# A change to a kernel

A Trainium2 kernel in raw Bass. Each change is traced through the code before it is run; then its result is given, and at the end why.

## The inputs

From the reference program:

~~~python
D_MODEL = 1024
BATCH = 1
SEQ = 256
DEPTH = 2
N_MIXERS = 2
HEAD_DIM = 64
MEM_LEN = 256
MEM_HEADS = 4
MIX_HEADS = D_MODEL // HEAD_DIM - MEM_HEADS
SWA_Q_HEADS = MIX_HEADS
SWA_KV_HEADS = MIX_HEADS // 4
WINDOW = 128
BLOCK = 128
DIFF_HEADS = MIX_HEADS // 2
DIFF_V_DIM = 2 * HEAD_DIM
N_EXPERTS = 64
TOP_K = 8
N_GROUPS = 8
TOPK_GROUPS = 4
EXPERT_HIDDEN = D_MODEL // 4
SHARED_HIDDEN = D_MODEL // 4
ROUTED_SCALE = 2.5
MOE_BLOCK = 256
DN_ALPHA = (2.0 * DEPTH) ** 0.25
DN_BETA = (8.0 * DEPTH) ** -0.25
LN_EPS = 1e-5
NEG = -1e30
kernel_name = 'hybrid_swa_sink_diffattn_memxattn_moe_deepnorm'
_drawn_inputs = setup_inputs
def setup_inputs(seed: int = 0) -> dict:
    key = jax.random.key(seed)
    ks = jax.random.split(key, 24)
    D = D_MODEL
    n_a = (DEPTH + 1) // 2
    n_b = DEPTH // 2
    sd = D ** -0.5
    nrm = lambda k, shape, scale: jax.random.normal(k, shape, jnp.float32) * scale
    qa, kva = SWA_Q_HEADS * HEAD_DIM, SWA_KV_HEADS * HEAD_DIM
    qb, vb = DIFF_HEADS * 2 * HEAD_DIM, DIFF_HEADS * DIFF_V_DIM
    mq = MEM_HEADS * HEAD_DIM
    w_in_a = jnp.concatenate([nrm(ks[0], (n_a, D, qa + kva), sd),
                              nrm(ks[1], (n_a, D, kva), sd * DN_BETA),
                              nrm(ks[2], (n_a, D, mq), sd)], axis=-1)
    w_in_b = jnp.concatenate([nrm(ks[3], (n_b, D, 2 * qb), sd),
                              nrm(ks[4], (n_b, D, vb), sd * DN_BETA),
                              nrm(ks[5], (n_b, D, mq), sd)], axis=-1)
    w_mem_kv = jnp.concatenate([nrm(ks[6], (DEPTH, D, mq), sd),
                                nrm(ks[7], (DEPTH, D, mq), sd * DN_BETA)], axis=-1)
    return {
        'x': nrm(ks[8], (BATCH, SEQ, D), 1.0),
        'mem': nrm(ks[9], (BATCH, MEM_LEN, D), 1.0),
        'w_in_a': w_in_a,
        'sinks': nrm(ks[10], (n_a, SWA_Q_HEADS), 0.5),
        'w_in_b': w_in_b,
        'lambda_qk': nrm(ks[11], (n_b, 4, HEAD_DIM), 0.1),
        'subln_g': 1.0 + nrm(ks[12], (n_b, DIFF_V_DIM), 0.02),
        'w_mem_kv': w_mem_kv,
        'w_out': nrm(ks[13], (DEPTH, D, D), sd * DN_BETA),
        'ln_g': 1.0 + nrm(ks[14], (DEPTH, 2, D), 0.02),
        'ln_b': nrm(ks[15], (DEPTH, 2, D), 0.02),
        'w_router': nrm(ks[16], (DEPTH, D, N_EXPERTS), sd),
        'router_bias': nrm(ks[17], (DEPTH, N_EXPERTS), 0.01),
        'w_gate': nrm(ks[18], (DEPTH, N_EXPERTS, D, EXPERT_HIDDEN), sd),
        'w_up': nrm(ks[19], (DEPTH, N_EXPERTS, D, EXPERT_HIDDEN), sd),
        'w_down': nrm(ks[20], (DEPTH, N_EXPERTS, EXPERT_HIDDEN, D), EXPERT_HIDDEN ** -0.5 * DN_BETA),
        'w_shared_gate': nrm(ks[21], (DEPTH, D, SHARED_HIDDEN), sd),
        'w_shared_up': nrm(ks[22], (DEPTH, D, SHARED_HIDDEN), sd),
        'w_shared_down': nrm(ks[23], (DEPTH, SHARED_HIDDEN, D), SHARED_HIDDEN ** -0.5 * DN_BETA),
    }
def setup_inputs(seed=0):
    import zlib
    import numpy as np
    out = dict(_drawn_inputs(seed))
    spreads = {}
    factors = {'sinks': 2.99, 'subln_g': 3.894}
    for name, (base, spread) in spreads.items():
        noise = np.random.default_rng([zlib.crc32(name.encode()), seed]).standard_normal(out[name].shape)
        drawn = base * np.exp(spread * noise) if base else spread * noise
        out[name] = __import__('jax').numpy.asarray(drawn.astype(out[name].dtype))
    for name, factor in factors.items():
        out[name] = (out[name] * factor).astype(out[name].dtype)
    return out
~~~

## The kernel

This version passes the check below. Parts that the changes do not touch are left out, as marked.

~~~python
import math
from contextlib import ExitStack
import numpy as np
import concourse.bass as bass
# ... lines 5 to 10 stand in the diff
AX_X = mybir.AxisListType.X
P = 128
D = 1024
SEQ = 256
MEM = 256
HD = 64
DEPTH = 2
MEM_HEADS = 4
MIX_HEADS = D // HD - MEM_HEADS
KV_HEADS = MIX_HEADS // 4
DIFF_HEADS = MIX_HEADS // 2
NE = 64
NGROUP = 8
PER_GROUP = NE // NGROUP
TOPK_GROUPS = 4
HID = D // 4
# ... lines 27 to 31 left out
KT = D // P
TT = SEQ // P
FT = HID // P
SLOTS = 64
RING = 4
SLOT_F32 = 3 * KT * HID
# ... lines 38 to 43 stand in the diff
def alibi_slopes(n):
    def pow2(m):
        start = 2.0 ** (-8.0 / m)
# ... lines 47 to 53 left out
def build_trunk(nc, x_in, mem_in, w_in_a, sinks, w_in_b, lambda_qk, subln_g, w_mem_kv, w_out, ln_g, ln_b,
# ... lines 55 to 82 left out
    for l in range(DEPTH):
        first = 0 if l == 0 else len(pre[0])
        for k, it in enumerate(pre[l]):
            slot_of[it] = (first + k) % RING
    expert_slot0 = [len(pre[0]) % RING, (len(pre[0]) + len(pre[1])) % RING]
    assert NE % RING == 0
    with ExitStack() as ctx:
        def sb(name, shape, dt=F32):
            return ctx.enter_context(nc.sbuf_tensor(name, shape, dt))
        named = {}
        def sem(name):
            if name not in named:
                named[name] = ctx.enter_context(nc.semaphore(name))
            return named[name]
        ring = sb("ring", [P, RING, SLOT_F32])
        x = sb("x", [P, TT, D])
# ... lines 99 to 106 stand in the diff
        qmT = work[:, 4608:5120].rearrange("p (t n) -> p t n", n=SEQ)
        kmT = work[:, 5120:5632].rearrange("p (t n) -> p t n", n=MEM)
        vm = work[:, 5632:6144].rearrange("p (t n) -> p t n", n=MEM_HEADS * HD)
# ... lines 110 to 139 stand in the diff
        lower = sb("lower", [P, NGROUP, NGROUP])
        sinkrow = sb("sinkrow", [P, MIX_HEADS])
        biasrow = sb("biasrow", [P, DEPTH, NE])
# ... lines 143 to 148 left out
        mv = sb("mv", [P, TT, 2])
        std = sb("std", [P, TT, 1])
        rstd = sb("rstd", [P, TT, 1])
        hsq = sb("hsq", [P, 12])
        square = work[:, 8706:8834]
        hstd = sb("hstd", [P, 12])
        hrstd = sb("hrstd", [P, 12])
        wr = sb("wr", [P, DEPTH, KT, NE])
        rsc = sb("rsc", [P, TT, NE])
        aff = sb("aff", [P, TT, NE])
        sel = sb("sel", [P, TT, NE])
        top2 = sb("top2", [P, TT, NGROUP, 8])
        gsc = sb("gsc", [P, TT, NGROUP])
        cmp1 = sb("cmp1", [P, TT, NGROUP, NGROUP])
        cmp2 = sb("cmp2", [P, TT, NGROUP, NGROUP])
        grank = sb("grank", [P, TT, NGROUP])
# ... lines 165 to 171 stand in the diff
        gsum = sb("gsum", [P, TT])
        grec = sb("grec", [P, TT])
        rank = sb("rank", [P, TT, NE])
# ... lines 175 to 178 left out
        banks = [ctx.enter_context(nc.psum_tensor(f"bank{i}", [P, 512], F32)) for i in range(8)]
        def by_row_run(w):
            return w.rearrange("(p k) n -> p k n", k=KT)
        def item_loads(it):
            l, name = it
            s = ring[:, slot_of[it], :]
            if name == "memkv":
                return [(s[:, 0:KT * 512].rearrange("p (k n) -> p k n", k=KT), by_row_run(w_mem_kv[l]))]
            if name == "shared":
                return expert_loads(s, ws_gate[l], ws_up[l], ws_down[l])
            if name[:3] == "out":
                half = int(name[3])
                src = w_out[l].rearrange("(k p) n -> p k n", p=P)[:, :, half * 512:half * 512 + 512]
                return [(s[:, 0:KT * 512].rearrange("p (k n) -> p k n", k=KT), src)]
# ... lines 193 to 231 left out
        def _(sp):
            sp.dma_start(x[:], x_in[0].rearrange("(t p) d -> p t d", p=P)).then_inc(sem("x_in"), 16)
            def load(it):
                for dst, src in item_loads(it):
                    sp.dma_start(dst, src).then_inc(sem(f"landed_{it[1]}_{it[0]}"), 16)
            def expert(l, i, k, part):
# ... lines 238 to 240 left out
                for dst, src in expert_loads(ring[:, slot, :], *srcs)[2 * part:2 * part + 2]:
                    sp.dma_start(dst, src).then_inc(sem(("gate_up_landed", "down_landed")[part] + f"{k}_{l}"), 16)
# ... lines 243 to 250 left out
            for l in range(DEPTH):
                for k, it in enumerate(pre[l]):
                    if k >= RING:
                        filled(sp, last_group(pre[l][k - RING]))
                    elif l > 0:
                        sp.wait_ge(sem(f"down_done_{l - 1}"), extra * NE + (NE - RING + 2 * (k // 2) + 2))
# ... lines 257 to 276 left out
        def _(pool):
# ... lines 278 to 307 left out
            for l in range(DEPTH):
# ... lines 309 to 318 left out
                for j in range(len(jobs[l]) + 1):
                    if l == 0 and j + 2 < len(jobs[l]):
                        sink(j + 2)
                    if j >= 1:
# ... lines 323 to 328 left out
                        before_old = [m for m, q in enumerate(products[l]) if q <= old]
                        if s >= NBUF:
                            pool.wait_ge(sem("turning"), (0 if l == 0 else len(products[0])) + len(before_old))
# ... lines 332 to 349 stand in the diff
            def transposes(src, g0, normed, tiles=range(TT)):
                for n, (t, half) in enumerate([(t, half) for t in tiles for half in range(2)]):
                    bank_free(pe, g0 + n)
                    if normed and half == 0:
                        pe.wait_ge(sem("normed"), normed - 1 + t)
                    for k in range(4):
                        last = pe.transpose(banks[(g0 + n) % 4][:, k * P:(k + 1) * P],
                                            src[:, t, 4 * half + k:D:KT], ident[:])
                    last.then_inc(sem("group"), 1)
            def product(dst, pairs):
                for n, (a, b) in enumerate(pairs):
                    last = pe.matmul(dst, a, b, start=(n == 0), stop=(n == len(pairs) - 1))
                return last
            def chunks(w, c0, m, moving):
                return [(w[:, k, c0:c0 + m], moving[:, k, :]) for k in range(KT)]
            def rows(stationary, t, w, c0, n):
                return [(stationary[:, k, t * P:(t + 1) * P], w[:, k, c0:c0 + n]) for k in range(KT)]
            for l in range(DEPTH):
# ... lines 368 to 398 left out
                if l == 0:
                    w = item_view((0, "in1"), 640)
                    for n in range(2):
# ... lines 402 to 404 left out
                        product(banks[g % 4][0:m, 0:SEQ], chunks(w, n * 2 * HD, m, xT)).then_inc(sem("group"), 1)
# ... lines 406 to 494 left out
                for n in range(4):
                    t, half = n // 2, n % 2
# ... lines 497 to 502 left out
                    product(banks[g % 4][:], rows(mixT, t, item_view(it, 512), 0, 512)).then_inc(sem("group"), 1)
# ... lines 504 to 525 left out
                pe.wait_ge(sem("chosen"), l + 1)
                g = G[l, "rank"]
                bank_free(pe, g)
                bank = banks[g % 4]
                product(bank[:, 0:NE], [(before[:], chosen[:, 0, :])])
                product(bank[:, NE:2 * NE], [(ones[:], chosen[:, 0, :]), (before[:], chosen[:, 1, :])])
                product(bank[:, 2 * NE:3 * NE], [(ones[:], chosen[:, 0, :]), (ones[:], chosen[:, 1, :])])\
# ... lines 533 to 538 left out
                for n in range(4):
                    t, half = n // 2, n % 2
                    bank_free(pe, g + n)
                    last = product(banks[(g + n) % 4][:], [(hsT[:, f, t * P:(t + 1) * P], wd[:, f, half * 512:half * 512 + 512])
                                                           for f in range(FT)])
                    last.then_inc(sem("group"), 1)
                for n in range(4):
# ... lines 546 to 580 stand in the diff
                    pe.wait_ge(s_("h_ready"), U + 1)
                    for f in range(FT):
                        last = pe.transpose(banks[3][:, f * P:(f + 1) * P], hidrow[:, f:HID:FT], ident[:])
                    last.then_inc(s_("h_turned"), 1)
                def down(U, b, rs):
                    for e in range(2):
                        pe.wait_ge(s_(f"down_landed{2 * b + e}"), rs * 16 + 16)
                    pe.wait_ge(s_("hT_ready"), U + 2)
                    w = [expert_view((expert_slot0[l] + 2 * b + e) % RING)[1] for e in range(2)]
                    for half in range(2):
                        for f in range(FT):
                            for e in range(2):
                                last = pe.matmul(banks[4 + half][slots_of(e), :], hT[:, f, slots_of(e)],
                                                 w[e][:, f, half * 512:half * 512 + 512], start=(f == 0), stop=(f == FT - 1))
                        last.then_inc(s_("down_done"), 1)
                def scatter(U, b, quarters=range(4)):
                    pe.wait_ge(s_("y_parted"), 2 * U + 2)
# ... lines 598 to 628 stand in the diff
                    g = G[l, name] + n
                    if (l, name, readers[G[l, name]:g + 1]) not in begun:
                        return
# ... lines 632 to 636 left out
            def turned_rows(name, dst):
                for n, g in share(name):
                    t, half = n // 2, n % 2
                    copy(dst[:, 4 * half:4 * half + 4, t * P:(t + 1) * P], bank_of(g, 4, P)).then_inc(done, 1)
# ... lines 641 to 643 left out
            for n, g in share("memkv"):
                copy((kmT, vm)[n], bank_of(g, 2, 256)).then_inc(done, 1)
# ... lines 646 to 649 left out
            for n, g in share("k"):
                if l == 0:
                    for head in ((0, 1) if n == 0 else (2,)):
                        src = banks[g % 4][head % 2 * HD:(head % 2 + 1) * HD, 0:SEQ]
                        copy(kT[0:HD, head, :], src)
                        last = copy(kT[HD:2 * HD, head, :], src)
                    last.then_inc(done, 1)
                else:
                    copy(kT[:, 2 * n:2 * n + 2, :], bank_of(g, 2, SEQ)).then_inc(done, 1)
            for n, g in share("v"):
                if l == 0:
                    copy(v[:, :, 0:192], bank_of(g, 2, 192)).then_inc(done, 1)
                else:
                    copy(v[:, n // 2, n % 2 * 384:n % 2 * 384 + 384], banks[g % 4][:, 0:384]).then_inc(done, 1)
            for n, g in share("qm"):
                scaled(qmT, bank_of(g, 2, SEQ)).then_inc(done, 1)
        @block.scalar
        def _(act):
            read = sem("read_by_A")
# ... lines 669 to 675 stand in the diff
                act.activation(std[:, t, :], mv[:, t, 1:2], ACT.Sqrt, bias=eps[:]).then_inc(sem("std"), 1)
            def copy(dst, src):
                return act.activation(dst, src, ACT.Copy)
            def scaled(dst, src):
                return act.activation(dst, src, ACT.Copy, scale=SCALE)
            rows = [(lamrow[:], lambda_qk[0].rearrange("(o a) b -> o a b", o=1).broadcast_to([P, 4, HD])),
                    (sublnrow[:], subln_g.broadcast_to([P, 2 * HD])),
                    (sinkrow[:], sinks.broadcast_to([P, MIX_HEADS])),
                    (biasrow[:], router_bias.rearrange("(o a) b -> o a b", o=1).broadcast_to([P, DEPTH, NE]))]
            rows += [(wr[:, l], by_row_run(w_router[l])) for l in range(DEPTH)]
            assert len(rows) == ROWS
# ... lines 687 to 693 stand in the diff
                    act.wait_ge(sem("lam_sum"), 1)
                    act.activation(lamv[:, 2:4], lamv[:, 0:2], ACT.Exp).then_inc(sem("lam_exp"), 1)
                base = 0 if l == 0 else len(jobs[0])
# ... lines 697 to 739 left out
                if l == 1:
                    act.wait_ge(sem("headed"), pbase + len(products[l]))
                    act.activation(hstd[:], hsq[:], ACT.Sqrt, bias=eps[:], scale=1.0 / (2 * HD)).then_inc(sem("head_std"), 1)
                    g = G[l, "heads"] + 1
                    filled(act, g)
                    copy(mixT[:, 2:4, :], bank_of(g, 2, SEQ)).then_inc(read, 1)
                def turned_x(t, n):
                    g = G[l, f"xr{t}"] + n
                    filled(act, g)
                    copy(xT[:, 4 * n:4 * n + 4, t * P:(t + 1) * P], bank_of(g, 4, P)).then_inc(read, 1)
                norm_std(2 * l, 0)
                turned_x(0, 0)
                turned_x(0, 1)
# ... lines 753 to 761 stand in the diff
                g = G[l, "hid"]
                filled(act, g)
                act.activation(sgs, bank_of(g, FT, SEQ), ACT.Silu).then_inc(read, 1)
                def s_(name):
                    return sem(f"{name}_{l}")
                def silu(U):
                    act.wait_ge(s_("hidden"), U + 1)
                    act.activation(sg, banks[2][:, 0:HID], ACT.Silu).then_inc(s_("silu"), 1)
# ... lines 770 to 812 stand in the diff
            link_count = 0
            def link(ins):
                nonlocal link_count
                link_count += 1
                ins.then_inc(sem("dve_link"), 1)
                dve.wait_ge(sem("dve_link"), link_count)
            def copy(dst, src):
                return dve.tensor_copy(dst, src)
            def scaled(dst, src):
                return dve.tensor_scalar(dst, src, SCALE, None, ALU.mult)
            def statistics(src, t, half):
                return dve.bn_stats(stats[:, t, half, :], src[:, t, half * 512:half * 512 + 512])
            def norm(n, src, t):
# ... lines 826 to 836 stand in the diff
                if l == 0:
                    dve.wait_ge(sem("const"), CONSTS)
                    dve.wait_ge(sem("rows"), ROWS * 16)
                    link(dve.tensor_tensor(lamp[:], lamrow[:, 0:4:2, :], lamrow[:, 1:4:2, :], ALU.mult))
                    dve.tensor_reduce(lamv[:, 0:2], lamp[:], AX_X, ALU.add).then_inc(sem("lam_sum"), 1)
                    dve.wait_ge(sem("lam_exp"), 1)
                    dve.scalar_tensor_tensor(out=lamv[:, 4:5], in0=lamv[:, 3:4], scalar=-lam_init, in1=lamv[:, 2:3],
                                             op0=ALU.add, op1=ALU.subtract)
                    link(dve.tensor_scalar(sublnrow[:], sublnrow[:], 1.0 - lam_init, None, ALU.mult))
# ... lines 846 to 848 left out
                def bias(j):
# ... lines 850 to 854 left out
                    src, dst = score_bank(s)[:, 0:w], score[s % NBUF][:, 0:w]
                    if kind == "mem":
                        copy(dst, src).then_inc(sem("score_read"), 1)
                    else:
                        dve.scalar_tensor_tensor(out=dst, in0=negdist[l][:, (1 - n) * P:2 * P], scalar=slopes[l][h], in1=src,
                                                 op0=ALU.mult, op1=ALU.add).then_inc(sem("score_read"), 1)
                    dve.wait_ge(sem("score_read"), s + 1)
                    if kind == "self" and l == 0:
                        dve.wait_ge(sem("sink_set"), j + 1 - TT * MEM_HEADS)
                        dst = score[s % NBUF][:, 0:w + 1]
                    link(dve.tensor_reduce(rowmax[:, j:j + 1], dst, AX_X, ALU.max))
                    dve.tensor_scalar(negmax[:, j:j + 1], rowmax[:, j:j + 1], -1.0, None, ALU.mult).then_inc(sem("biased"), 1)
# ... lines 867 to 885 left out
                if l == 1:
                    dve.wait_ge(sem("headed"), pbase + len(products[l]))
                    dve.wait_ge(sem("head_std"), 1)
                    link(dve.reciprocal(hrstd[:], hstd[:]))
                    for h in range(DIFF_HEADS):
                        for t in range(TT):
                            hd = heads[:, t, h * P:(h + 1) * P]
                            dve.scalar_tensor_tensor(out=hd, in0=hd, scalar=hrstd[:, TT * h + t:TT * h + t + 1], in1=sublnrow[:],
                                                     op0=ALU.mult, op1=ALU.mult).then_inc(sem("heads_normed"), 1)
                    for n in (0, 2):
                        g = G[l, "heads"] + n
                        filled(dve, g)
                        copy(mixT[:, 2 * n:2 * n + 2, :], bank_of(g, 2, SEQ)).then_inc(read, 1)
                for n in range(4):
                    t, half = n // 2, n % 2
                    g = G[l, "y"] + n if n < 3 else G[l, "y3"]
                    filled(dve, g)
                    xs = x[:, t, half * 512:half * 512 + 512]
                    dve.scalar_tensor_tensor(out=xs, in0=xs, scalar=ALPHA, in1=banks[g % 4][:], op0=ALU.mult, op1=ALU.add)\
                       .then_inc(read, 1)
                    evacuated(dve, g)
                    last = statistics(x, t, half)
                    if half == 1:
                        link(last)
                        norm(2 * l, x, t)
# ... lines 911 to 916 stand in the diff
                link(dve.tensor_tensor(sel[:], aff[:], biasrow[:, l:l + 1, :].broadcast_to([P, TT, NE]), ALU.add))
                for t in range(TT):
                    for n in range(NGROUP):
                        last = dve.max(top2[:, t, n, :], sel[:, t, n * PER_GROUP:(n + 1) * PER_GROUP])
                link(last)
                link(dve.tensor_tensor(gsc[:], top2[:, :, :, 0], top2[:, :, :, 1], ALU.add))
                this = gsc[:].rearrange("p t (g o) -> p t g o", o=1).broadcast_to([P, TT, NGROUP, NGROUP])
                for t in range(TT):
                    other = gsc[:, t:t + 1, :].broadcast_to([P, NGROUP, NGROUP])
                    dve.tensor_tensor(cmp1[:, t], other, this[:, t], ALU.is_gt)
                    last = dve.tensor_tensor(cmp2[:, t], other, this[:, t], ALU.is_equal)
                link(last)
                for t in range(TT):
                    last = dve.tensor_tensor(cmp2[:, t], cmp2[:, t], lower[:], ALU.mult)
                link(last)
                link(dve.tensor_tensor(cmp1[:], cmp1[:], cmp2[:], ALU.add))
                link(dve.tensor_reduce(grank[:], cmp1[:], AX_X, ALU.add))
                link(dve.tensor_scalar(gmask[:], grank[:], float(TOPK_GROUPS), None, ALU.is_lt))
                link(dve.tensor_scalar(goff[:], gmask[:], BIG, -BIG, ALU.mult, ALU.add))
                for t in range(TT):
                    grouped = sel[:, t, :].rearrange("p (g e) -> p g e", g=NGROUP)
                    m = gmask[:, t, :].rearrange("p (g o) -> p g o", o=1).broadcast_to([P, NGROUP, PER_GROUP])
# ... lines 939 to 947 left out
                dve.tensor_tensor(chosen[:], rsc[:], sel[:], ALU.not_equal).then_inc(sem("chosen"), 1)
                dve.wait_ge(sem("chosen"), l + 1)
# ... lines 950 to 956 left out
                link(copy(gp[0], gate[:]))
                link(dve.tensor_tensor(gate[:], gate[:], gp[0], ALU.subtract))
                link(copy(gp[1], gate[:]))
                link(dve.tensor_tensor(gp[2], gate[:], gp[1], ALU.subtract))
                g = G[l, "rank"]
                filled(dve, g)
                link(dve.tensor_copy(rank[:], bank_of(g, TT, NE)))
                dve.tensor_reduce(cmax[:], banks[g % 4][:, 2 * NE:3 * NE], AX_X, ALU.max).then_inc(read, 1)
                evacuated(dve, g)
                link(dve.scalar_tensor_tensor(out=rank[:], in0=rank[:], scalar=1.0, in1=chosen[:], op0=ALU.add, op1=ALU.mult))
                link(dve.tensor_scalar(rank[:], rank[:], -1.0, None, ALU.add))
                for n in range(3):
                    last = dve.tensor_scalar(more[:, n:n + 1], cmax[:], float(SLOTS * (n + 1)), None, ALU.is_gt)
                link(last)
                link(dve.tensor_reduce(nround[:], more[:], AX_X, ALU.add))
                dve.tensor_copy(slot_no[:], iota0[:]).then_inc(sem(f"slots_set_{l}"), 1)
                dve.tensor_copy(nround_i[:, l:l + 1], nround[:]).then_inc(sem(f"routed_{l}"), 1)
                dve.wait_ge(sem(f"routed_{l}"), 1)
                g = G[l, "up"]
                evacuated(dve, G[l, "hid"])
# ... lines 977 to 983 stand in the diff
                    filled(dve, g)
                    part = slice(half * 512, half * 512 + 512)
                    dve.scalar_tensor_tensor(out=acc[:, t, part], in0=x[:, t, part], scalar=ALPHA, in1=banks[g % 4][:],
                                             op0=ALU.mult, op1=ALU.add).then_inc(read, 1)
# ... lines 988 to 1057 stand in the diff
                for t in range(TT):
                    for half in range(2):
                        last = statistics(acc, t, half)
                    link(last)
                    norm(2 * l + 1, acc, t)
_INS = ["x", "mem", "w_in_a", "sinks", "w_in_b", "lambda_qk", "subln_g", "w_mem_kv", "w_out", "ln_g", "ln_b", "w_router",
        "router_bias", "w_gate", "w_up", "w_down", "w_shared_gate", "w_shared_up", "w_shared_down"]
def kernel(**inputs):
# ... lines 1066 to 1069 left out
    for name in _INS:
        a = np.ascontiguousarray(inputs[name])
        arrays[f"in_{name}"] = a
        args.append(nc.dram_tensor(f"in_{name}", a.shape, mybir.dt.from_np(a.dtype), kind="ExternalInput").ap())
    out = nc.dram_tensor("out_x", (1, SEQ, D), F32, kind="ExternalOutput").ap()
# ... lines 1075 to 1077 left out
~~~

## The check

Each version is built for the chip and then run in the instruction-level simulator with its race detector on. The run must end, and the outputs must be finite and agree with the reference within bounds. A version can fail by a data race, a semaphore race, a deadlock, NaN or inf, wrong values, a read of memory that it has not written, or a refusal by the build. The simulator fills memory that was never written with NaN and refuses most reads of bytes that still belong to an earlier tile.

## Change 1, to the kernel above

~~~diff
--- before.py
+++ after.py
@@ -5,6 +5,7 @@
 from concourse import mybir
 F32 = mybir.dt.float32
 BF16 = mybir.dt.bfloat16
+F32R = mybir.dt.float32r
 I32 = mybir.dt.int32
 ALU = mybir.AluOpType
 ACT = mybir.ActivationFunctionType
@@ -38,6 +39,9 @@
 PAIRS = NE // 2
 UNROLL = RING // 2
 STEPS = PAIRS // UNROLL
+OCTET = 8
+OCT_PAIRS = OCTET // 2
+OCTETS = NE // OCTET
 MASKED = -1.0e32
 BIG = 1.0e30
 NBUF = 4
@@ -99,8 +103,13 @@
         xT = sb("xT", [P, KT, SEQ])
         memT = sb("memT", [P, KT, MEM])
         acc = sb("acc", [P, TT, D])
-        lnrow = sb("lnrow", [P, 2, 2, D])
+        lnrow = sb("lnrow", [P, 2, D])
+        work_at = nc.sbuf_base
         work = sb("work", [P, 9216])
+        xhalf_at = nc.sbuf_base
+        xhalf = sb("xhalf", [P, 2, TT, D], F32R)
+        def over(name, shape, at, dt=F32):
+            return nc.alloc_sbuf_tensor_at(name, shape, dt, offset=at)
         qT = work[:, 0:1536].rearrange("p (t n) -> p t n", n=SEQ)
         kT = work[:, 1536:3072].rearrange("p (t n) -> p t n", n=SEQ)
         v = work[:, 3072:4608].rearrange("p (t n) -> p t n", n=768)
@@ -110,30 +119,29 @@
         mixT = work[:, 6144:8192].rearrange("p (t n) -> p t n", n=SEQ)
         heads = xT[:, 0:6, :].rearrange("p a b -> p (a b)").rearrange("p (t n) -> p t n", n=768)
         memnat = work[:, 0:2048].rearrange("p (t n) -> p t n", n=D)
-        xg = [work[:, i * 1024:(i + 1) * 1024].rearrange("p (k s) -> p k s", k=KT) for i in range(2)]
-        hidrow = work[:, 2048:2304]
-        hT = work[:, 2304:2560].rearrange("p (f s) -> p f s", f=FT)
-        sg = work[:, 2560:2816]
-        yp = work[:, 3072:4608].bitcast(BF16).rearrange("p (i n) -> p i n", i=3)
-        hot = [work[:, 4608 + i * 128:4736 + i * 128].bitcast(BF16).rearrange("p (t s) -> p t s", t=TT) for i in range(2)]
-        back = [work[:, 4864 + i * 128:4992 + i * 128].bitcast(BF16).rearrange("p (t n) -> p t n", t=TT) for i in range(2)]
-        yrest = work[:, 5120:6144]
-        xp = [work[:, 6144 + i * 1024:7168 + i * 1024].bitcast(BF16).rearrange("p (t k c) -> p t k c", t=TT, k=KT) for i in range(3)]
+        xg = work[:, 0:4096].rearrange("p (k s) -> p k s", k=KT)
+        hidrow = work[:, 4096:4352]
+        hT = work[:, 4352:4608].rearrange("p (f s) -> p f s", f=FT)
+        sg = work[:, 4608:4864]
+        hot = [work[:, 4864 + i * 128:4992 + i * 128].bitcast(BF16).rearrange("p (t s) -> p t s", t=TT) for i in range(2)]
+        yhalf = over("yhalf", [P, 2, D], work_at + 4 * 5120, F32R)
+        hot8 = over("hot8", [P, TT, OCTET * SLOTS], work_at + 4 * 7168, F32R)
+        back = [over(f"back{i}", [P, TT, P], work_at + 4 * (8192 + 256 * i), F32R) for i in range(OCT_PAIRS)]
         hsT = work[:, 0:512].rearrange("p (f n) -> p f n", f=FT)
         sgs = work[:, 512:1024].rearrange("p (f n) -> p f n", f=FT)
         scratch = acc[:].rearrange("p t n -> p (t n)")
         score = [scratch[:, i * 257:(i + 1) * 257] for i in range(NBUF)]
         prob = [scratch[:, 1028 + i * 257:1028 + (i + 1) * 257] for i in range(3)] + [work[:, 8192:8449]]
-        soft = [sb(f"soft{i}", [P, 256]) for i in range(3)] + [work[:, 8450:8706]]
-        softT = [sb(f"softT{i}", [P, 2, P]) for i in range(2)]
+        soft = [over(f"soft{i}", [P, 256], xhalf_at + 1024 * i) for i in range(3)] + [work[:, 8450:8706]]
+        softT = [over(f"softT{i}", [P, 2, P], xhalf_at + 4096 + 1024 * i) for i in range(2)]
         rowmax = sb("rowmax", [P, 32])
         negmax = sb("negmax", [P, 32])
         rowsum = sb("rowsum", [P, 32])
         rden = sb("rden", [P, 32])
         ident = sb("ident", [P, P])
         ident_bf = sb("ident_bf", [P, P], BF16)
-        ones = sb("ones", [P, P])
-        before = sb("before", [P, P])
+        ones = sb("ones", [P, P], BF16)
+        before = sb("before", [P, P], BF16)
         negdist = [sb(f"negdist{l}", [P, 2 * P]) for l in range(DEPTH)]
         iota0 = sb("iota0", [P, SLOTS])
         slot_no = sb("slot_no", [P, SLOTS])
@@ -165,7 +173,7 @@
         gmask = sb("gmask", [P, TT, NGROUP])
         goff = sb("goff", [P, TT, NGROUP])
         top8 = sb("top8", [P, TT, 8])
-        chosen = sb("chosen", [P, TT, NE])
+        chosen = sb("chosen", [P, TT, NE], BF16)
         gate = sb("gate", [P, TT, NE])
         gparts = sb("gparts", [P, TT, NE, 3], BF16)
         gcol = sb("gcol", [P, 2])
@@ -332,18 +340,6 @@
                             pool.wait_ge(sem("softened"), s - 2)
                         pool.tensor_scalar(soft[s % NBUF][:, 0:w], prob[s % NBUF][:, 0:w], rden[:, j - 1:j], None, ALU.mult)\
                             .then_inc(sem("softened"), 1)
-                pool.wait_ge(sem("xp0"), l + 1)
-                whole = x[:].rearrange("p t (c k) -> p t k c", k=KT)
-                rest = acc[:].rearrange("p t (k c) -> p t k c", k=KT)
-                parted = sem(f"parted_{l}")
-                for t in range(TT):
-                    last = pool.tensor_tensor(rest[:, t], whole[:, t], xp[0][:, t], ALU.subtract)
-                    last.then_inc(parted, 1)
-                pool.wait_ge(parted, 2)
-                pool.tensor_copy(xp[1], rest).then_inc(parted, 1)
-                pool.wait_ge(parted, 3)
-                for t in range(TT):
-                    pool.tensor_tensor(xp[2][:, t], rest[:, t], xp[1][:, t], ALU.subtract).then_inc(parted, 1)
         @block.tensor
         def _(pe):
             pe.wait_ge(sem("const"), IDENT)
@@ -546,35 +542,38 @@
                     evacuated(pe, g + n)
                 def s_(name):
                     return sem(f"{name}_{l}")
-                def front(U, i, b):
-                    e = RING * i + 2 * b
+                def gather(O, backs):
+                    pe.wait_ge(s_("hot8_ready"), O + 1)
+                    for k in range(KT):
+                        pe.wait_ge(s_(("xg_act", "xg_dve")[k % 2]), 4 * O + k // 2 + 1)
+                        if k == 1 and backs is not None:
+                            pe.wait_ge(s_("back_ready"), backs + 1)
+                            pe.wait_ge(s_("gcol_ready"), backs + 1)
+                        last = product(banks[k % 2][:], [(xhalf[:, part, t, k:D:KT], hot8[:, t, :])
+                                                         for t in range(TT) for part in range(2)])
+                        last.then_inc(s_("gathered"), 1)
+                def turn_back(U, e, b):
                     pe.wait_ge(s_("hot_ready"), U + 1)
-                    pe.wait_ge(s_("xg_act"), U + 1)
-                    pe.wait_ge(s_("xg_dve"), U + 1)
-                    for k in range(KT):
-                        last = product(banks[k // 4][:, (k % 4) * P:(k % 4 + 1) * P],
-                                       [(part[:, t, k, :], hot[b][:, t, :]) for t in range(TT) for part in xp])
-                        if k % 4 == 3:
-                            last.then_inc(s_("gathered"), 1)
                     pe.wait_ge(s_("back_ready"), U + 1)
                     pe.wait_ge(s_("gcol_ready"), U + 1)
-                    pe.wait_ge(s_("hT_ready"), U + 1)
                     for t in range(TT):
-                        pe.transpose(banks[3][:, 256 + t * 64:320 + t * 64].bitcast(BF16), hot[b][:, t, :], ident_bf[:])
-                    product(banks[3][:, 384:390],
+                        pe.transpose(banks[1][:, t * 64:64 + t * 64].bitcast(BF16), hot[b][:, t, :], ident_bf[:])
+                    product(banks[1][:, 128:134],
                             [(hot[b][:, t, :], gparts[:, t, bass.ds(e, 2), :].rearrange("p e i -> p (e i)")) for t in range(TT)])\
                         .then_inc(s_("hot_used"), 1)
                 def slots_of(e):
                     return slice(e * SLOTS, (e + 1) * SLOTS)
-                def gate_up(U, b, rs):
+                def gate_up(U, O, j, rs):
+                    b = j % 2
                     for e in range(2):
                         pe.wait_ge(s_(f"gate_up_landed{2 * b + e}"), rs * 32 + 32)
-                    pe.wait_ge(s_("xg_act"), U + 2)
-                    pe.wait_ge(s_("xg_dve"), U + 2)
+                    if j == 0:
+                        pe.wait_ge(s_("xg_act"), 4 * O + 5)
+                        pe.wait_ge(s_("xg_dve"), 4 * O + 5)
                     w = [expert_view((expert_slot0[l] + 2 * b + e) % RING)[0] for e in range(2)]
                     for k in range(KT):
                         for e in range(2):
-                            last = pe.matmul(banks[2][slots_of(e), :], xg[b][:, k, slots_of(e)], w[e][:, k],
+                            last = pe.matmul(banks[2][slots_of(e), :], xg[:, k, slots_of(2 * j + e)], w[e][:, k],
                                              start=(k == 0), stop=(k == KT - 1))
                     last.then_inc(s_("hidden"), 1)
                 def turn_h(U):
@@ -598,31 +597,37 @@
                     for q in quarters:
                         t, half = q // 2, q % 2
                         pe.wait_ge(s_("added"), 4 * U + q + 3)
-                        product(banks[6 + q % 2][:], [(back[b][:, t, :], yp[:, n, half * 512:half * 512 + 512]) for n in range(3)])\
+                        product(banks[6 + q % 2][:], [(back[b][:, t, :], yhalf[:, n, half * 512:half * 512 + 512]) for n in range(2)])\
                             .then_inc(s_("scattered"), 1)
-                def unit(r, i, b, first=False, last=False):
-                    U = r * PAIRS + UNROLL * i + b
-                    rs = r * STEPS + i
-                    gate_up(U, b, rs)
+                def unit(r, o, j, first=False, last=False):
+                    O = r * OCTETS + o
+                    U = O * OCT_PAIRS + j
+                    b = j % 2
+                    rs = 2 * O + j // 2
+                    gate_up(U, O, j, rs)
                     if not first:
-                        scatter(U - 1, 1 - b, (0, 1))
+                        scatter(U - 1, (j - 1) % OCT_PAIRS, (0, 1))
+                    if not last:
+                        turn_back(U + 1, OCTET * o + 2 * j + 2, 1 - b)
                     turn_h(U)
                     if not first:
-                        scatter(U - 1, 1 - b, (2, 3))
-                    if not last:
-                        front(U + 1, i + b, 1 - b)
+                        scatter(U - 1, (j - 1) % OCT_PAIRS, (2, 3))
+                    if not last and j == OCT_PAIRS - 1:
+                        gather(O + 1, U + 2)
                     down(U, b, rs)
-                pe.wait_ge(sem(f"parted_{l}"), 5)
+                pe.wait_ge(sem("xlo"), TT * (l + 1))
                 with pe.Fori(0, rounds) as r:
-                    front(r * PAIRS, 0, 0)
-                    unit(r, 0, 0, first=True)
-                    unit(r, 0, 1)
-                    with pe.Fori(1, STEPS - 1) as i:
-                        unit(r, i, 0)
-                        unit(r, i, 1)
-                    unit(r, STEPS - 1, 0)
-                    unit(r, STEPS - 1, 1, last=True)
-                    scatter(r * PAIRS + PAIRS - 1, 1)
+                    gather(r * OCTETS, None)
+                    pe.wait_ge(s_("xg_dve"), r * 4 * OCTETS + 5)
+                    turn_back(r * PAIRS, 0, 0)
+                    for j in range(OCT_PAIRS):
+                        unit(r, 0, j, first=(j == 0))
+                    with pe.Fori(1, OCTETS - 1) as o:
+                        for j in range(OCT_PAIRS):
+                            unit(r, o, j)
+                    for j in range(OCT_PAIRS):
+                        unit(r, OCTETS - 1, j, last=(j == OCT_PAIRS - 1))
+                    scatter(r * PAIRS + PAIRS - 1, OCT_PAIRS - 1)
         def evacuate(eng, me, l, copy, scaled):
             def share(name):
                 for n in range(len(readers)):
@@ -669,7 +674,7 @@
             act.dma_start(memnat, mem_in[0].rearrange("(t p) d -> p t d", p=P)).then_inc(sem("mem_in"), 16)
             def load_norm(n):
                 for i, w in enumerate((ln_g, ln_b)):
-                    act.dma_start(lnrow[:, n % 2, i, :], w[n // 2, n % 2:n % 2 + 1, :].broadcast_to([P, D]))\
+                    act.dma_start(lnrow[:, i, :], w[n // 2, n % 2:n % 2 + 1, :].broadcast_to([P, D]))\
                        .then_inc(sem(f"lnrow{n}"), 16)
             def norm_std(n, t):
                 act.wait_ge(sem("stats"), TT * n + t + 1)
@@ -687,7 +692,6 @@
             for dst, src in rows:
                 act.dma_start(dst, src).then_inc(sem("rows"), 16)
             load_norm(0)
-            load_norm(1)
             for l in range(DEPTH):
                 evacuate(act, "A", l, copy, scaled)
                 if l == 0:
@@ -753,9 +757,9 @@
                 norm_std(2 * l, 1)
                 turned_x(1, 1)
                 act.wait_ge(sem("normed"), 4 * l + 2)
-                copy(xp[0], x[:].rearrange("p t (c k) -> p t k c", k=KT)).then_inc(sem("xp0"), 1)
-                if l == 0:
-                    load_norm(2)
+                for t in range(TT):
+                    copy(xhalf[:, 0, t, :], x[:, t, :]).then_inc(sem("xhi"), 1)
+                load_norm(2 * l + 1)
                 g = G[l, "logit"]
                 filled(act, g)
                 act.activation(rsc[:], bank_of(g, TT, NE), ACT.Exp, scale=-1.0).then_inc(read, 1)
@@ -770,43 +774,47 @@
                 def hT_out(U):
                     act.wait_ge(s_("h_turned"), U + 1)
                     copy(hT, banks[3][:, 0:FT * P].rearrange("p (f s) -> p f s", f=FT)).then_inc(s_("hT_ready"), 1)
-                def y_out(U, b):
-                    act.wait_ge(s_("gcol_ready"), U + 2)
+                def y_out(U):
                     for half in range(2):
                         act.wait_ge(s_("down_done"), 2 * U + half + 1)
-                        act.activation(yp[:, 0, half * 512:half * 512 + 512], banks[4 + half][:], ACT.Copy,
-                                       scale=gcol[:, b:b + 1]).then_inc(s_("y_first"), 1)
-                def gathered(U, b):
-                    act.wait_ge(s_("gathered"), 2 * U + 1)
-                    copy(xg[b][:, 0:4, :], banks[0][:].rearrange("p (k s) -> p k s", k=4)).then_inc(s_("xg_act"), 1)
+                        copy(yhalf[:, 0, half * 512:half * 512 + 512], banks[4 + half][:]).then_inc(s_("y_first"), 1)
+                def gathered(O):
+                    for k in range(0, KT, 2):
+                        act.wait_ge(s_("gathered"), KT * O + k + 2)
+                        copy(xg[:, k, :], banks[0][:]).then_inc(s_("xg_act"), 1)
+                def back_out(U, b):
                     act.wait_ge(s_("hot_used"), U + 3)
-                    copy(back[b], banks[3][:, 256:384].bitcast(BF16).rearrange("p (t n) -> p t n", t=TT)).then_inc(s_("back_ready"), 1)
-                def unit(r, i, b, first=False, last=False):
-                    U = r * PAIRS + i * UNROLL + b
+                    copy(back[b][:], banks[1][:, 0:128].bitcast(BF16).rearrange("p (t n) -> p t n", t=TT)).then_inc(s_("back_ready"), 1)
+                def unit(r, o, j, last=False):
+                    O = r * OCTETS + o
+                    U = O * OCT_PAIRS + j
                     silu(U)
+                    if not last:
+                        back_out(U + 1, (j + 1) % OCT_PAIRS)
                     hT_out(U)
-                    if not last:
-                        gathered(U + 1, 1 - b)
-                    y_out(U, b)
+                    if not last and j == OCT_PAIRS - 1:
+                        gathered(O + 1)
+                    y_out(U)
                 act.sem_inc(s_("xg_act"), 1)
                 act.sem_inc(s_("back_ready"), 1)
                 act.sem_inc(s_("hT_ready"), 1)
                 act.wait_ge(s_("routed"), 1)
                 rounds = act.value_load(nround_i[0:1, l:l + 1], min_val=0, max_val=3) + 1
                 with act.Fori(0, rounds) as r:
-                    gathered(r * PAIRS, 0)
-                    unit(r, 0, 0, first=True)
-                    unit(r, 0, 1)
-                    with act.Fori(1, STEPS - 1) as i:
-                        unit(r, i, 0)
-                        unit(r, i, 1)
-                    unit(r, STEPS - 1, 0)
-                    unit(r, STEPS - 1, 1, last=True)
+                    gathered(r * OCTETS)
+                    back_out(r * PAIRS, 0)
+                    for j in range(OCT_PAIRS):
+                        unit(r, 0, j)
+                    with act.Fori(1, OCTETS - 1) as o:
+                        for j in range(OCT_PAIRS):
+                            unit(r, o, j)
+                    for j in range(OCT_PAIRS):
+                        unit(r, OCTETS - 1, j, last=(j == OCT_PAIRS - 1))
                 for t in range(TT):
                     norm_std(2 * l + 1, t)
                 if l == 0:
                     act.wait_ge(sem("normed"), 4)
-                    load_norm(3)
+                    load_norm(2)
         @block.vector
         def _(dve):
             read = sem("read_by_D")
@@ -826,11 +834,11 @@
                 dve.bn_aggr(mv[:, t, :], stats[:, t, :, :]).then_inc(sem("stats"), 1)
                 dve.wait_ge(sem("stats"), TT * n + t + 1)
                 dve.wait_ge(sem(f"lnrow{n}"), 32)
-                link(dve.scalar_tensor_tensor(out=x[:, t, :], in0=src[:, t, :], scalar=mv[:, t, 0:1], in1=lnrow[:, n % 2, 0, :],
+                link(dve.scalar_tensor_tensor(out=x[:, t, :], in0=src[:, t, :], scalar=mv[:, t, 0:1], in1=lnrow[:, 0, :],
                                               op0=ALU.subtract, op1=ALU.mult))
                 dve.wait_ge(sem("std"), TT * n + t + 1)
                 link(dve.reciprocal(rstd[:, t, :], std[:, t, :]))
-                dve.scalar_tensor_tensor(out=x[:, t, :], in0=x[:, t, :], scalar=rstd[:, t, :], in1=lnrow[:, n % 2, 1, :],
+                dve.scalar_tensor_tensor(out=x[:, t, :], in0=x[:, t, :], scalar=rstd[:, t, :], in1=lnrow[:, 1, :],
                                          op0=ALU.mult, op1=ALU.add).then_inc(sem("normed"), 1)
             for l in range(DEPTH):
                 evacuate(dve, "D", l, copy, scaled)
@@ -911,6 +919,10 @@
                 g = G[l, "xr1"]
                 filled(dve, g)
                 copy(xT[:, 0:4, P:2 * P], bank_of(g, 4, P)).then_inc(read, 1)
+                for t in range(TT):
+                    dve.wait_ge(sem("xhi"), TT * l + t + 1)
+                    dve.tensor_tensor(xhalf[:, 1, t, :], x[:, t, :], xhalf[:, 0, t, :].bitcast(F32), ALU.subtract)\
+                       .then_inc(sem("xlo"), 1)
                 evacuated(dve, G[l, "logit"])
                 link(dve.tensor_scalar(aff[:], rsc[:], 1.0, None, ALU.add))
                 link(dve.reciprocal(aff[:], aff[:]))
@@ -977,7 +989,6 @@
                 filled(dve, g)
                 dve.tensor_tensor(hsT, sgs, bank_of(g, FT, SEQ), ALU.mult).then_inc(read, 1)
                 rounds = dve.value_load(nround_i[0:1, l:l + 1], min_val=0, max_val=3) + 1
-                dve.wait_ge(sem(f"parted_{l}"), 5)
                 for n in range(4):
                     t, half = n // 2, n % 2
                     g = G[l, "down"] + n
@@ -988,70 +999,83 @@
                 evacuated(dve, G[l, "down"] + 3)
                 def s_(name):
                     return sem(f"{name}_{l}")
-                def one_hot(U, i, b, r):
-                    e = RING * i + 2 * b
+                def equal(dst, e, n, r):
+                    dve.wait_ge(s_("slots_set"), r + 1)
+                    shape = [P, TT, n, SLOTS]
+                    slots = slot_no[:].rearrange("p (o u s) -> p o u s", o=1, u=1).broadcast_to(shape)
+                    ranks = rank[:, :, bass.ds(e, n)].rearrange("p t (e o) -> p t e o", o=1).broadcast_to(shape)
+                    return dve.tensor_tensor(dst.rearrange("p t (e s) -> p t e s", e=n), slots, ranks, ALU.is_equal)
+                def one_hot(U, e, b, r):
                     dve.wait_ge(s_("hot_used"), U + 1)
-                    dve.wait_ge(s_("slots_set"), r + 1)
-                    shape = [P, TT, 2, SLOTS]
-                    slots = slot_no[:].rearrange("p (o u s) -> p o u s", o=1, u=1).broadcast_to(shape)
-                    ranks = rank[:, :, bass.ds(e, 2)].rearrange("p t (e o) -> p t e o", o=1).broadcast_to(shape)
-                    h4 = hot[b].rearrange("p t (e s) -> p t e s", e=2)
-                    dve.tensor_tensor(h4, slots, ranks, ALU.is_equal).then_inc(s_("hot_ready"), 1)
-                def gathered(U, b):
-                    dve.wait_ge(s_("gathered"), 2 * U + 2)
-                    copy(xg[b][:, 4:8, :], banks[1][:].rearrange("p (k s) -> p k s", k=4)).then_inc(s_("xg_dve"), 1)
+                    equal(hot[b], e, 2, r).then_inc(s_("hot_ready"), 1)
+                def one_hot8(O, e, r):
+                    dve.wait_ge(s_("gathered"), KT * O + 1)
+                    equal(hot8[:], e, OCTET, r).then_inc(s_("hot8_ready"), 1)
+                def gathered(O):
+                    for k in range(1, KT, 2):
+                        dve.wait_ge(s_("gathered"), KT * O + k + 2)
+                        copy(xg[:, k, :], banks[1][:]).then_inc(s_("xg_dve"), 1)
                 def slot_gates(U, b):
                     dve.wait_ge(s_("back_ready"), U + 2)
                     for e in range(2):
                         half = slice(e * SLOTS, (e + 1) * SLOTS)
-                        last = dve.tensor_reduce(gcol[half, b:b + 1], banks[3][half, 384 + 3 * e:387 + 3 * e], AX_X, ALU.add)
+                        last = dve.tensor_reduce(gcol[half, b:b + 1], banks[1][half, 128 + 3 * e:131 + 3 * e], AX_X, ALU.add)
                     last.then_inc(s_("gcol_ready"), 1)
-                def hidden(U):
+                def hidden(U, b):
                     dve.wait_ge(s_("silu"), U + 1)
-                    dve.tensor_tensor(hidrow, sg, banks[2][:, HID:2 * HID], ALU.mult).then_inc(s_("h_ready"), 1)
-                def y_out(U, b):
+                    dve.wait_ge(s_("gcol_ready"), U + 2)
+                    dve.scalar_tensor_tensor(out=hidrow, in0=sg, scalar=gcol[:, b:b + 1], in1=banks[2][:, HID:2 * HID],
+                                             op0=ALU.mult, op1=ALU.mult).then_inc(s_("h_ready"), 1)
+                def y_out(U):
                     for half in range(2):
                         part = slice(half * 512, half * 512 + 512)
                         dve.wait_ge(s_("y_first"), 2 * U + half + 1)
-                        dve.scalar_tensor_tensor(out=yrest[:, part], in0=banks[4 + half][:], scalar=gcol[:, b:b + 1], in1=yp[:, 0, part],
-                                                 op0=ALU.mult, op1=ALU.subtract).then_inc(s_("y_rest"), 1)
-                        dve.wait_ge(s_("y_rest"), 2 * U + half + 1)
-                        copy(yp[:, 1, part], yrest[:, part]).then_inc(s_("y_second"), 1)
-                        dve.wait_ge(s_("y_second"), 2 * U + half + 1)
-                        dve.tensor_tensor(yp[:, 2, part], yrest[:, part], yp[:, 1, part], ALU.subtract).then_inc(s_("y_parted"), 1)
-                def add(U):
-                    for q in range(4):
+                        dve.tensor_tensor(yhalf[:, 1, part], banks[4 + half][:], yhalf[:, 0, part].bitcast(F32), ALU.subtract)\
+                           .then_inc(s_("y_parted"), 1)
+                def add(U, quarters=range(4)):
+                    for q in quarters:
                         t, half = q // 2, q % 2
                         a = acc[:, t, half * 512:half * 512 + 512]
                         dve.wait_ge(s_("scattered"), 4 * U + q + 1)
                         dve.wait_ge(s_("added"), 4 * U + q + 1)
                         dve.tensor_tensor(a, a, banks[6 + q % 2][:], ALU.add).then_inc(s_("added"), 1)
-                def unit(r, i, b, first=False, last=False):
-                    U = r * PAIRS + i * UNROLL + b
+                def unit(r, o, j, first=False, last=False):
+                    O = r * OCTETS + o
+                    U = O * OCT_PAIRS + j
+                    b = j % 2
                     if not last:
-                        one_hot(U + 1, i + b, 1 - b, r)
-                    hidden(U)
+                        one_hot(U + 1, OCTET * o + 2 * j + 2, 1 - b, r)
+                    hidden(U, b)
                     if not first:
-                        add(U - 1)
+                        add(U - 1, (0, 1))
                     if not last:
-                        gathered(U + 1, 1 - b)
                         slot_gates(U + 1, 1 - b)
-                    y_out(U, b)
+                    if not first:
+                        add(U - 1, (2, 3))
+                    if j == 0 and not last_octet:
+                        one_hot8(O + 1, OCTET * o + OCTET, r)
+                    if not last and j == OCT_PAIRS - 1:
+                        gathered(O + 1)
+                    y_out(U)
                 dve.sem_inc(s_("gcol_ready"), 1)
                 dve.sem_inc(s_("xg_dve"), 1)
                 dve.sem_inc(s_("added"), 4)
                 dve.sem_inc(s_("hot_used"), 2)
+                dve.sem_inc(s_("gathered"), 1)
                 with dve.Fori(0, rounds) as r:
+                    last_octet = False
+                    one_hot8(r * OCTETS, 0, r)
                     one_hot(r * PAIRS, 0, 0, r)
-                    gathered(r * PAIRS, 0)
+                    gathered(r * OCTETS)
                     slot_gates(r * PAIRS, 0)
-                    unit(r, 0, 0, first=True)
-                    unit(r, 0, 1)
-                    with dve.Fori(1, STEPS - 1) as i:
-                        unit(r, i, 0)
-                        unit(r, i, 1)
-                    unit(r, STEPS - 1, 0)
-                    unit(r, STEPS - 1, 1, last=True)
+                    for j in range(OCT_PAIRS):
+                        unit(r, 0, j, first=(j == 0))
+                    with dve.Fori(1, OCTETS - 1) as o:
+                        for j in range(OCT_PAIRS):
+                            unit(r, o, j)
+                    last_octet = True
+                    for j in range(OCT_PAIRS):
+                        unit(r, OCTETS - 1, j, last=(j == OCT_PAIRS - 1))
                     add(r * PAIRS + PAIRS - 1)
                     dve.tensor_scalar(slot_no[:], slot_no[:], float(SLOTS), None, ALU.add).then_inc(s_("slots_set"), 1)
                 dve.wait_ge(s_("added"), (rounds * PAIRS + 1) * 4)
~~~

### Trace

1. Hunks in order.
- `F32R`, `OCTET = 8`, `OCT_PAIRS = 4`, `OCTETS = 8` are added.
- `lnrow` loses its parity axis. `xhalf` [P,2,TT,D] F32R is new; `over` places tensors at byte offsets.
- `xg` becomes [P,8,512] at work 0:4096; `hidrow`, `hT`, `sg`, `hot` move; `yhalf`, `hot8`, `back[0..3]` are F32R overlays on `work`; `yp`, `yrest`, `xp` go.
- `soft[0..2]`, `softT` become F32 overlays on `xhalf`.
- `ones`, `before`, `chosen` become BF16.
- The pool split block goes, with `xp0` and `parted`.
- PE: `front` becomes `gather` (banks 0, 1) and `turn_back` (bank 1, columns 0:134); `gate_up`, `scatter` and loops follow; `xlo` replaces `parted`.
- ACT: `load_norm` moves; the `xhi` copy is new; `y_out`, `gathered`, `back_out` change.
- DVE: `norm` indices, `xlo` subtract, `one_hot8`, `gathered`, `slot_gates`, gate moved into `hidden`, `y_out`, split `add`, `gathered` preset 1.

2. Space per partition. Added: `xhalf` 16384 B. Freed: `lnrow` 8192, `soft` 3072, `softT` 2048, `ones` and `before` 512, `chosen` 256, together 14080. Growth is 2304 B; lines 143 to 148 and 175 to 178 are left out, so no total can be formed. In `work`: `hot` ends at 5120, `yhalf` 5120:7168, `hot8` 7168:8192, `back` 8192:9216. All fit.

3. Operands. Matmuls pair F32R with F32R (`xhalf` with `hot8`, `back` with `yhalf`) and BF16 with BF16 (`before`, `chosen`; `hot`, `gparts`). The gather output is 512 fp32 columns, one bank. `hidden` has one PSUM tensor input. The Trainium skill does not say whether ACT or DVE may write F32R; the builder's answer is not printed. Each overlay is written under its own name before it is read: `xhalf` by the `xhi` and `xlo` instructions, `hot8` by `one_hot8`, `yhalf` by both `y_out`, `back` by `back_out`.

4. `lnrow` reuse. `load_norm(2 * l + 1)` follows `act.wait_ge(sem("normed"), 4 * l + 2)`, posted by the last reader of norm 2l. `load_norm(2)` follows `normed >= 4`. Readers wait `lnrow{n} >= 32`, both DMAs. No overlap.

5. `gathered` counts. Preset 1; gather O, chunk k posts 8O+k+2, the value both copiers wait for. `xg_act` preset 1, four posts per octet. PE chunk k waits 4O+k//2+1: k=0 needs the previous octet's last copy, k=2 needs the copy of k=0 (4O+2), k=6 needs 4O+4. `gate_up` at j=0 waits 4O+5, the last copy on each engine. `one_hot8(O+1)` waits 8O+9, the end of gather O, before overwriting `hot8`. Is `xg` overwritten under `gate_up(U, j=3)`? The copy waits on a gather matmul, and the Trainium skill, "TensorE: Matmul & The Clock Gate", states that matmuls finish in program order. Closed by that order.

6. Bank 1, shared by `gather` and `turn_back`. `hot_used` preset 2; `turn_back(U)` posts U+3. `back_out(U)` waits U+3 and posts `back_ready` U+2; `slot_gates(U)` waits U+2 and posts `gcol_ready` U+2, so ACT and DVE read in turn. `turn_back(U)` waits both at U+1, the readers of U-1.
- j=3, O=0, U=3: `turn_back(4)` writes bank 1; `gather(1, 5)` at k=1 waits 6, the readers of pair 4.
- `turn_back(5)` sits in the unit U=4 after `gate_up`'s `xg_dve >= 9`, the last bank 1 copy.
- Round start: `xg_dve >= r*32+5` precedes `turn_back(r * PAIRS)`. `gather(8, None)` has no back wait, but `turn_h(31)` waited `h_ready >= 32`, and `hidden(31)` waited `gcol_ready >= 33`.
Bank 1 holds one engine at a time.

7. Bank 3: the wait `pe.wait_ge(s_("hT_ready"), U + 1)` left with `front`. `turn_h(U)` overwrites bank 3, read by `hT_out(U-1)`, which posts U+1. `down(U-1)` stands earlier on PE and waits `hT_ready >= U + 1`. That line covers it.

8. Banks 4, 5 and `yhalf`. `down(U)` follows `scatter(U-1)`, which waits `y_parted >= 2U`, the DVE reads; at a round start the closing `scatter` does it. ACT `y_out(U)` waits `down_done`, later than both halves of `scatter(U-1)` on PE. DVE follows ACT through `y_first`. Ordered.

9. `back` ring of four. `back_out(U+1)` writes slot (j+1)%4, last read by `scatter(U-3)`, which precedes `turn_back(U+1)` on PE. Bank 2: `gate_up(U+1)` follows `turn_h(U)` and its `h_ready` wait. `gcol[:, 1-b]` is rewritten by `slot_gates(U+1)`, last read by `hidden(U-1)`; `back_ready` U+3 traces through `turn_back(U+1)` to `turn_h(U-1)`. `hidrow`: `silu(U+1)` follows `gate_up(U+1)`, after `turn_h(U)`.

10. Deadlock, unit j=3. PE: gate_up, scatter(0,1), turn_back, turn_h, scatter(2,3), gather, down. DVE: one_hot, hidden, add(0,1), slot_gates, add(2,3), gathered, y_out. `scatter(U-1, q)` waits `added >= 4(U-1)+q+3`; with preset 4, add q posts 4(U-1)+q+5, so q=2 needs add q=0. DVE reaches it after `hidden`. `slot_gates` needs `back_out`, on ACT after `silu`. `gather` k=1 needs `slot_gates`, already issued. `one_hot8` at j=0 needs a finished gather. Expert slices end at 62:64 (o=7, j=2) and 56:64 (o=6). `rs = 2O + j//2` equals the old step count. No cycle appears.

11. Entry to the loop. `xhi` copies follow `normed >= 4l+2`; `xlo` waits `xhi`; PE waits `xlo >= 2(l+1)`. `softT` readers are PE products, earlier than the y groups behind `normed`. `hot8` over `mixT` 7168:8192 is written after those same y groups. `xg` over `hsT`, `sgs`: copies wait on gather matmuls, after the shared down products. `gather(0)` takes banks 0, 1 after `evacuated(pe, g + n)`. The removed DVE `parted` wait guarded pool use of `acc`, which is gone.

12. Next layer over the overlays. Pool writes `soft` (now `xhalf` bytes) in layer 1 using `rden`, downstream of scores that follow all gathers on PE; the pool's waits at lines 323 to 328 are left out. `back[0..2]` overlap `prob[3]`, `soft[3]`, `square`; the layer 0 use of `prob[3]` and `soft[3]` precedes the y groups.

13. Values. The gate now scales `hidrow` per slot partition before the down product, which is linear, so the result is equal. The 0/1 entries of `chosen`, `ones`, `before` are exact in bf16 and counts accumulate in fp32. High plus low F32R parts rebuild x and y closely. `x[:, t, k:D:KT]` keeps the row order of `by_row_run`. The fills of `ones` and `before` are in left-out lines.

14. Weighing. No printed line yields a certain fault. The open points are builder treatment of F32R and overlays, and 2304 B of growth. The riskiest new access is the gather write into bank 1 at k=1, closed by `if k == 1 and backs is not None` with its two waits. The forecast is a pass.

Verdict before the run: it passes the check (chance of passing: 66 in 100).

### Result

The version passed the check. It also gave the right result on a Trainium2 chip.

## Why change 1 passed

A near version failed with a data race:

~~~text
RaceCondition: Single-core race (core 0)
READ(back0_51) without proper synchronization with prior op WRITE(back0_51) which is Activation instruction #140, but this READ is only synchronized with Activation instructions through #139.
Prior Instruction I-4620 : ACT Activation wait:S[hot_used_0]>=R[Activation_tmp_4617] out=[dt.float32r@back0_51_set:[[256, 128], [1, 256]]] in=[dt.bfloat16@bank1_set:[[1024, 128], [1, 256]], 0, 1, 0] func=ActivationFunctionType.Copy  update:S[back_ready_0]++1
[cut]
~~~

From that version to this one:

~~~diff
--- before.py
+++ after.py
@@ -127,5 +127,5 @@
         yhalf = over("yhalf", [P, 2, D], work_at + 4 * 5120, F32R)
         hot8 = over("hot8", [P, TT, OCTET * SLOTS], work_at + 4 * 7168, F32R)
-        back = [over(f"back{i}", [P, TT, P], work_at + 4 * (8192 + 256 * i), F32R) for i in range(2)]
+        back = [over(f"back{i}", [P, TT, P], work_at + 4 * (8192 + 256 * i), F32R) for i in range(OCT_PAIRS)]
         hsT = work[:, 0:512].rearrange("p (f n) -> p f n", f=FT)
         sgs = work[:, 512:1024].rearrange("p (f n) -> p f n", f=FT)
@@ -607,10 +607,10 @@
                     gate_up(U, O, j, rs)
                     if not first:
-                        scatter(U - 1, 1 - b, (0, 1))
+                        scatter(U - 1, (j - 1) % OCT_PAIRS, (0, 1))
                     if not last:
                         turn_back(U + 1, OCTET * o + 2 * j + 2, 1 - b)
                     turn_h(U)
                     if not first:
-                        scatter(U - 1, 1 - b, (2, 3))
+                        scatter(U - 1, (j - 1) % OCT_PAIRS, (2, 3))
                     if not last and j == OCT_PAIRS - 1:
                         gather(O + 1, U + 2)
@@ -628,5 +628,5 @@
                     for j in range(OCT_PAIRS):
                         unit(r, OCTETS - 1, j, last=(j == OCT_PAIRS - 1))
-                    scatter(r * PAIRS + PAIRS - 1, 1)
+                    scatter(r * PAIRS + PAIRS - 1, OCT_PAIRS - 1)
         def evacuate(eng, me, l, copy, scaled):
             def share(name):
@@ -791,5 +791,5 @@
                     silu(U)
                     if not last:
-                        back_out(U + 1, 1 - j % 2)
+                        back_out(U + 1, (j + 1) % OCT_PAIRS)
                     hT_out(U)
                     if not last and j == OCT_PAIRS - 1:
~~~

The weakest place is `back`, which ACT writes in `back_out` and PE reads in `scatter`. The rule comes from the code: `back_out(U + 1)` has one wait, `hot_used >= U + 4`, posted by `turn_back(U + 1)`. It is therefore ordered only after PE work issued up to that product. The Trainium skill, "TensorE: Matmul & The Clock Gate", states that matmuls finish in program order.

On PE, `turn_back(U + 1)` stands between `scatter(U - 1, ..., (0, 1))` and `scatter(U - 1, ..., (2, 3))`. In the near version, `back_out(U + 1, 1 - j % 2)` wrote the slot `1 - b` that both calls read. At U = 1, pair 2 is written into `back0` while quarters 2 and 3 of pair 0 may still read it. The message names the write: I-4620, an ACT copy from `bank1` into `back0_51` waiting on `hot_used_0`. The reader is cut from the message, but `scatter` is the only printed reader of `back`, and `scatter(U - 1, 1 - b, (2, 3))` fits the counts. It follows `turn_h(U)`, whose `h_ready` wait reaches back through `hidden(U)` to `silu(U)`. That is the ACT instruction just before `back_out(U + 1)`, as #139 stands just before #140. On a chip it could use the wrong pair's one-hot (not run).

The passing version keeps the same waits. `range(OCT_PAIRS)` gives four slots: ACT writes `(j + 1) % OCT_PAIRS` while PE reads `(j - 1) % OCT_PAIRS`, two apart. The written slot was last read by `scatter(U - 3)` in unit U - 2, wholly before `turn_back(U + 1)`.

The trace in hindsight. Step 9 decided it: slot "(j+1)%4, last read by `scatter(U-3)`" precedes `turn_back(U+1)` on PE, which is the order the two-slot version lacked. Step 14 ranked the bank 1 gather write as riskiest; the observed failure lies in the `back` ring. The build, the simulator pass and the chip run settle the doubts over F32R writes from ACT and DVE, the overlays and the 2304 B of growth. Steps 11, 12 and 13 rested partly on left-out lines: the `softT` readers, the pool's waits, and the fills of `ones` and `before`.

To carry over. When the instruction that releases a ring-slot writer is moved earlier in a PE loop, or the slot's readers are split into two calls, list every reader of that slot issued after the releasing increment. Where that increment is the writer's only wait, the slot written must have its last reader before that increment, or the ring is too shallow.
